# A change to a kernel

A Trainium2 kernel in raw Bass. Each change is traced through the code before it is run; then its result is given, and at the end why.

## The inputs

From the reference program:

~~~python
D_MODEL = 1024
BATCH = 1
SEQ = 512
DEPTH = 2
N_A_LAYERS = DEPTH // 2
N_B_LAYERS = DEPTH - N_A_LAYERS
HGRN_EXPAND = 128
HGRN_HEADS = D_MODEL // HGRN_EXPAND
HGRN_DK = HGRN_EXPAND
HGRN_DV = D_MODEL // HGRN_HEADS
HGRN_CHUNK = 64
MLA_HEADS = 16
MLA_NOPE = 128
MLA_ROPE = 64
MLA_V = 128
MLA_Q_LORA = 256
MLA_KV_LORA = 256
ROPE_THETA = 10000.0
QBLOCK = 128
D_FF = 4 * D_MODEL
EPS = 1e-6
DEPTH_2 = 1
ATT_HEADS = 16
ATT_HEAD_DIM = 64
KV_LATENT = 128
IDX_HEADS = 8
IDX_DIM = 64
TOPK_MAX = 256
Q_BLOCK = 128
REL_BUCKETS = 32
REL_MAX_DIST = 128
SSM_INNER = 2 * D_MODEL
SSM_HEAD_DIM = 64
SSM_HEADS = SSM_INNER // SSM_HEAD_DIM
SSM_GROUPS = 4
SSM_HEADS_PER_GROUP = SSM_HEADS // SSM_GROUPS
SSM_STATE = 128
SSM_CONV = 4
SSM_CHUNK = 128
SSM_XBC = SSM_INNER + 2 * SSM_GROUPS * SSM_STATE
FFN_DIM = 2816
FFN_CONV = 3
IN_COLS = sum(IN_SPLITS)
_drawn_inputs = setup_inputs
def setup_inputs(seed=0):
    out = dict(first_inputs(seed))
    for name, value in second_inputs(seed + 1).items():
        if name != "x":
            out[name + "_2"] = value
    return out
def setup_inputs(seed=0):
    import zlib
    import numpy as np
    out = dict(_drawn_inputs(seed))
    spreads = {}
    factors = {'hgrn_g_norm': 3.061,
     'mla_norm': 8.0,
     'mla_q_norm': 8.0,
     'kv_in_norm': 6.525,
     'kv_norm': 6.883,
     'kv_norm_2': 4.536,
     'conv_ssm_b_2': 7.754,
     'conv_ffn_b_2': 8.0,
     'd_skip_2': 3.829,
     'ssm_norm_2': 4.352,
     'norm_ffn_2': 2.923}
    for name, (base, spread) in spreads.items():
        noise = np.random.default_rng([zlib.crc32(name.encode()), seed]).standard_normal(out[name].shape)
        drawn = base * np.exp(spread * noise) if base else spread * noise
        out[name] = __import__('jax').numpy.asarray(drawn.astype(out[name].dtype))
    for name, factor in factors.items():
        out[name] = (out[name] * factor).astype(out[name].dtype)
    return out
~~~

## The kernel

This version passes the check below. Parts that the changes do not touch are left out, as marked.

~~~python
from contextlib import ExitStack
import numpy as np
import concourse.bass as bass
from concourse import mybir
from concourse.alu_op_type import AluOpType as ALU
ACT = mybir.ActivationFunctionType
AX = mybir.AxisListType
F32 = mybir.dt.float32
F32R = mybir.dt.float32r
I32 = mybir.dt.int32
P = 128
D = 1024
S = 512
KT = D // P
ST = S // P
EPS = 1e-6
NEG = -1e30
TAKEN = -3e38
HEADS = 8
LEVELS = [64, 32, 16, 8, 4, 2, 1]
AHEADS = 16
MLA_SCALE = float(192) ** -0.5
D_FF = 4096
FFN = 2816
FT = FFN // P
TOPK = 128
SLOTS = 4
LOOK = SLOTS - 1
BLK = 8
STREAM = [
# ... lines 31 to 37 left out
TILES = -(-sum(n for _, n in STREAM) // (BLK * SLOTS)) * SLOTS
COLS = [
# ... lines 40 to 46 left out
COL = {}
NCOLS = 0
# ... lines 49 to 51 left out
BUCKETS = 32
DISTS = 3 * P
def build(nc, stream, cols, rope, bucket, w_uk2, w_uv2, x_in, rel_bias, toep_dram, out):
    ctx = ExitStack()
    with ctx:
        BASE = 16512
        def at(name, kb, shape, dt=F32):
            return nc.alloc_sbuf_tensor_at(name, shape, dt, offset=BASE + int(kb * 1024))
        def sem(name):
            return ctx.enter_context(nc.semaphore(name))
        bank = [ctx.enter_context(nc.psum_tensor(f"bank{i}", [P, 512], F32)) for i in range(8)]
        C = at("consts", 0, [P, NCOLS])
        identr, negr = at("ident_r", 206, [P, P], F32R), at("neg_r", 206.5, [P, P], F32R)
        raw = at("w_raw", 12, [P, SLOTS, BLK * P])
        whi = at("w_hi", 28, [P, SLOTS, BLK * P], F32R)
        wlo = at("w_lo", 44, [P, SLOTS, BLK * P], F32R)
        h = at("residual", 60, [P, KT, S])
        xh = at("x_hi", 76, [P, KT, S], F32R)
        xl = at("x_lo", 92, [P, KT, S], F32R)
        sq = at("squares", 108, [P, KT, S])
        rstd = at("rstd", 124, [P, S])
        nt = at("normed", 126, [P, 4, S])
        hsq, sqsum = at("h_squares", 196, [P, 4, S]), at("square_sum", 204, [P, S])
        def col(name, j=0, n=1):
            return C[:, COL[name] + j:COL[name] + j + n]
        ident, ones = col("ident", 0, P), col("ones", 0, P)
        raw_loaded = [sem(f"raw_loaded{s}") for s in range(SLOTS)]
        hi_ready = [sem(f"hi_ready{s}") for s in range(SLOTS)]
        lo_ready = sem("lo_ready")
        slots_free = sem("slots_free")
        pe_step, act_step, dve_step = sem("pe_step"), sem("act_step"), sem("dve_step")
        consts_loaded, extra_loaded, stored = sem("consts_loaded"), sem("extra_loaded"), sem("stored")
        toep_stored, toep_loaded = sem("toep_stored"), sem("toep_loaded")
        def joiner(e, mine, others):
            steps = [0]
            def join():
                steps[0] += 1
                e.drain().then_inc(mine, 1)
                for o in others:
                    e.wait_ge(o, steps[0])
            return join
        block = ctx.enter_context(nc.Block())
        class Flow:
            def __init__(self, name, more=""):
                self.full = sem(name + "_full")
                self.free = sem(name + "_free")
                self.a = sem(name + "_act") if "a" in more else None
                self.b = sem(name + "_dve") if "b" in more else None
                self.c = sem(name + "_gated") if "c" in more else None
        class Norm:
            def __init__(self, src, gain, oh=None, ol=None, o32=None, rstd=rstd, summed=False,
                         known=False):
                self.rs, self.summed, self.known = rstd, summed, known
                self.src, self.gain, self.oh, self.ol, self.o32 = src, gain, oh, ol, o32
                self.tiles0, self.split0, self.norm0 = norm_counts
                norm_counts[0] += 0 if summed or known else len(src)
                norm_counts[1] += len(src) if oh else 0
                norm_counts[2] += 0 if known else 1
                self.lo = norm_lo
        norm_counts = [0, 0, 0]
        norm_sq, norm_sum, norm_rstd = sem("norm_squares"), sem("norm_sum"), sem("norm_rstd")
        norm_tile, norm_hi, norm_lo = sem("norm_tile"), sem("norm_hi"), sem("norm_lo")
        def tiles(t, n, first=0):
            return [t[:, first + j, :] for j in range(n)]
        def gains(name, n):
            return [col(name, j) for j in range(n)]
        def norm_pe(e, n):
            k = len(n.src)
            if n.known:
                return
            if n.summed:
                e.matmul(bank[7][:, :], ones, sqsum[:, :], start=True, stop=True).then_inc(norm_sum, 1)
                return
            for j in range(k):
                e.wait_ge(norm_sq, n.tiles0 + j + 1)
                mm = e.matmul(bank[7][:, :], ones, sq[:, j, :], start=j == 0, stop=j == k - 1)
            mm.then_inc(norm_sum, 1)
        def norm_act(e, n):
            k = len(n.src)
            if not n.known:
                if not n.summed:
                    for j in range(k):
                        e.activation(sq[:, j, :], n.src[j], ACT.Square).then_inc(norm_sq, 1)
                e.wait_ge(norm_sum, n.norm0 + 1)
                e.activation(n.rs[:, :], bank[7][:, :], ACT.Ln, scale=1.0 / (k * P), bias=col("eps"))
                e.drain()
                e.activation(n.rs[:, :], n.rs[:, :], ACT.Exp, scale=-0.5).then_inc(norm_rstd, 1)
            if n.oh is not None:
                for j in range(k):
                    e.wait_ge(norm_tile, n.split0 + j + 1)
                    e.activation(n.oh[j], nt[:, j % 4, :], ACT.Copy).then_inc(norm_hi, 1)
        def norm_dve(e, n):
            k = len(n.src)
            if not n.known:
                e.wait_ge(norm_rstd, n.norm0 + 1)
            if n.oh is None:
                for j in range(k):
                    e.scalar_tensor_tensor(n.o32[j], n.src[j], n.gain[j], n.rs[:, :], ALU.mult, ALU.mult)
                return
            def low(j):
                e.wait_ge(norm_hi, n.split0 + j + 1)
                e.tensor_tensor(n.ol[j], nt[:, j % 4, :], n.oh[j].bitcast(F32),
                                ALU.subtract).then_inc(norm_lo, 1)
            for j in range(k):
                e.scalar_tensor_tensor(nt[:, j % 4, :], n.src[j], n.gain[j], n.rs[:, :],
                                       ALU.mult, ALU.mult).then_inc(norm_tile, 1)
                if j >= 1:
                    low(j - 1)
            low(k - 1)
        class Split:
            def __init__(self, name, src, oh, ol):
                self.src, self.oh, self.ol = src, oh, ol
                self.hi, self.lo, self.split0 = sem(name + "_hi"), sem(name + "_lo"), 0
        def split_act(e, s):
            for src, oh in zip(s.src, s.oh):
                e.activation(oh, src, ACT.Copy).then_inc(s.hi, 1)
        def split_dve(e, s):
            for j, (src, oh, ol) in enumerate(zip(s.src, s.oh, s.ol)):
                e.wait_ge(s.hi, j + 1)
                e.tensor_tensor(ol, src, oh.bitcast(F32), ALU.subtract).then_inc(s.lo, 1)
        hq, hk = at("hgrn_q", 108, [P, HEADS, S]), at("hgrn_k", 124, [P, HEADS, S])
        hb, hv = at("hgrn_logf", 140, [P, HEADS, S]), at("hgrn_v", 156, [P, ST, D])
        hg, ht = at("hgrn_gate", 172, [P, HEADS, S]), at("hgrn_t", 188, [P, HEADS, S])
        hx, hs = at("hgrn_x", 76, [P, HEADS, S]), at("hgrn_scores", 92, [P, HEADS, S])
        htmp = at("hgrn_tmp", 188, [P, 4, S])
        lb, oml = at("hgrn_lb", 204, [P, 8]), at("hgrn_oml", 204.25, [P, 8])
        lbt = at("hgrn_lbt", 204.5, [P, 3, 8])
        ebl = at("hgrn_ebl", 205, [P, HEADS * ST])
        HH = D_FF // P // 2
        uh, ul = at("hidden_hi", 108, [P, HH, S], F32R), at("hidden_lo", 140, [P, HH, S], F32R)
        ur, ut = at("relu", 172, [P, 4, S]), at("relu_sq", 180, [P, 4, S])
        ckv, cq = at("mla_ckv", 134, [P, 2, S]), at("mla_cq", 138, [P, 2, S])
        ckh, ckl = at("mla_ckv_hi", 142, [P, 2, S], F32R), at("mla_ckv_lo", 146, [P, 2, S], F32R)
        cqh, cql = at("mla_cq_hi", 150, [P, 2, S], F32R), at("mla_cq_lo", 154, [P, 2, S], F32R)
        kr, rp = at("mla_k_rope", 158, [P, S]), at("rope_table", 162, [P, 2, S])
        rt = at("rope_tmp", 166, [P, 4, S])
        mo = at("mla_o", 174, [P, AHEADS, S])
        rstd2 = at("rstd_kv", 174, [P, S])
        gk, gq = at("mla_gk", 76, [P, 4, S]), at("mla_gq", 84, [P, 4, S])
        gr, gv = at("mla_gq_rope", 92, [P, 2, S]), at("mla_gv", 96, [P, ST, 4 * P])
        moh, mol = at("mla_o_hi", 76, [P, AHEADS, S], F32R), at("mla_o_lo", 108, [P, AHEADS, S], F32R)
        pr, pt = at("probs", 104, [P, 3, S]), at("probs_t", 110, [P, ST, S])
        mx, nm = at("row_max", 122, [P, 64]), at("neg_max", 122.25, [P, 64])
        rs, ri = at("row_sum", 122.5, [P, 64]), at("row_inv", 122.75, [P, 64])
        AOFF = 28
        pr2, pt2 = at("probs2", 104 + AOFF, [P, 3, S]), at("probs_t2", 110 + AOFF, [P, ST, S])
        tgh, tgl = at("toeplitz_hi", 124, [P, 4, 2 * P], F32R), at("toeplitz_lo", 128, [P, 4, 2 * P], F32R)
        mx2, nm2 = at("row_max2", 122 + AOFF, [P, 64]), at("neg_max2", 122.25 + AOFF, [P, 64])
        rs2, ri2 = at("row_sum2", 122.5 + AOFF, [P, 64]), at("row_inv2", 122.75 + AOFF, [P, 64])
        dq2 = at("dsa_q", 151, [P, 8, S])
        dql, dlo = at("dsa_qlat", 167, [P, 4, S]), at("dsa_lat", 175, [P, 4, S])
        dc, dcn = at("dsa_c", 183, [P, S]), at("dsa_c_nat", 185, [P, ST, P])
        dsm = at("dsa_selected", 187, [P, ST, S], F32R)
        tp = at("toeplitz", 108, [P, AHEADS, 2 * P])
        dnat = at("small_nat", 204, [P, ST, P])
        dqi, dki = at("dsa_qidx", 132, [P, 4, S]), at("dsa_kidx", 140, [P, S])
        dsmall, dcraw = at("dsa_small", 142, [P, S]), at("dsa_craw", 144, [P, S])
        dre = at("dsa_relu", 167, [P, 4, S])
        dsc, dwk = at("dsa_score", 175, [P, 3, S]), at("dsa_work", 126, [P, 3, S])
        dm8 = at("dsa_max8", 181, [P, 3, 8])
        drow = at("dsa_bias_row", 181.25, [AHEADS, DISTS])
        wuk, wuv = at("dsa_wuk", 195, [P, 8, P]), at("dsa_wuv", 199, [P, AHEADS, 64])
        boh, rb = at("bucket_onehot", 146, [BUCKETS, DISTS]), at("rel_bias", 147.5, [BUCKETS, AHEADS])
        ath, atl = at("att_hi", 108, [P, 8, S], F32R), at("att_lo", 124, [P, 8, S], F32R)
        mg = at("merged", 188, [P, 8, S])
        gsig = at("gate_sig", 140, [P, 4, S])
        xbc = at("ssm_xbc", 108, [P, 24, S])
        xs = xbc
        cu, ca = at("conv_in", 156, [P, 2, S + 4]), at("conv_acc", 160.25, [P, 4, S])
        cs = at("conv_sig", 168.25, [P, 2, S])
        sdt, sad = at("ssm_dt", 156, [P, ST, 32]), at("ssm_adt", 156.5, [P, ST, 32])
        sac, sat = at("ssm_acum", 157, [P, ST, 32]), at("ssm_atot", 157.5, [P, ST, 32])
        sds, scd = at("ssm_decay_states", 158, [P, ST, 32]), at("ssm_chunk_decay", 158.5, [P, ST, 32])
        sam = at("ssm_a", 159, [P, 32])
        sah, sal = at("ssm_acum_t_hi", 159.25, [32, S], F32R), at("ssm_acum_t_lo", 204, [32, S], F32R)
        sxn, sbn = at("ssm_x_nat", 161.25, [P, ST, S]), at("ssm_b_nat", 169.25, [P, ST, P])
        scb = at("ssm_cb", 171.25, [P, ST, P])
        sgt = [[at("ssm_g00", 173.25, [P, S]), at("ssm_g01", 175.25, [P, S])],
               [at("ssm_g10", 183.25, [P, S]), at("ssm_g11", 169.25, [P, S])]]
        sst, sxd = at("ssm_state", 177.25, [P, 3, S]), at("ssm_xd", 183.25, [P, S])
        sz = at("ssm_softplus", 177.25, [P, 6, P])
        sea = [at("ssm_exp_a0", 185.25, [P, S]), at("ssm_exp_a1", 10, [P, S])]
        gss = at("gate_ssm", 140, [P, 8, S])
        zt = at("z_tmp", 156, [P, 4, S])
        zsum, zsq = at("y_square_sum", 164, [P, 4, S]), at("y_squares", 172, [P, 4, S])
        grs = at("y_rstd", 180, [P, 4, S])
        yh, yl = at("y_hi", 76, [P, 16, S], F32R), at("y_lo", 156, [P, 16, S], F32R)
        fh, fl = at("ffn_hi", 108, [P, FT, S], F32R), at("ffn_lo", 152, [P, FT, S], F32R)
        fu, fa = at("ffn_in", 196, [P, S + 4]), at("ffn_gate", 198.25, [P, S])
        fv, fs = at("ffn_val", 200.25, [P, S]), at("ffn_sig", 202.25, [P, S])
        @block.sync
        def _(e):
            e.dma_start(C[:, :], cols).then_inc(consts_loaded, 16)
            e.dma_start(h[:, :, :], x_in).then_inc(consts_loaded, 16)
            for s in range(SLOTS):
                e.dma_start(raw[:, s, :], stream[s]).then_inc(raw_loaded[s], 16)
            with e.Fori(1, TILES // SLOTS) as i:
                for s in range(SLOTS):
                    e.wait_ge(lo_ready, SLOTS * i + (s + 1 - SLOTS))
                    e.dma_start(raw[:, s, :], stream[SLOTS * i + s]).then_inc(raw_loaded[s], 16)
        @block.gpsimd
        def _(e):
            def may_cast(s, turn, tile):
                e.wait_ge(raw_loaded[s], 16 * turn + 16)
                e.wait_ge(slots_free, tile + 1)
            def cast(s):
                e.dma_start(whi[:, s, :], raw[:, s, :]).then_inc(hi_ready[s], 16)
            def low(s, turn):
                e.wait_ge(hi_ready[s], 16 * turn + 16)
                e.tensor_tensor(wlo[:, s, :], raw[:, s, :], whi[:, s, :].bitcast(F32),
                                ALU.subtract).then_inc(lo_ready, 1)
            for s in range(2):
                may_cast(s, 0, s)
                cast(s)
            last = TILES // SLOTS - 1
            with e.Fori(0, last) as i:
                for s in range(SLOTS):
                    n = (s + 2) % SLOTS
                    may_cast(n, i + (s + 2) // SLOTS, SLOTS * i + (s + 2))
                    low(s, i)
                    cast(n)
            for s in range(SLOTS):
                if s < 2:
                    may_cast(s + 2, last, SLOTS * last + s + 2)
                low(s, last)
                if s < 2:
                    cast(s + 2)
        flow = {n: Flow(n, more) for n, more in (
            ("hgrn_q", "a"), ("hgrn_f", "a"), ("hgrn_g", "a"), ("hgrn_o", "a"), ("mlp0_up0", "ab"),
            ("mlp0_down0", ""), ("mlp0_up1", "ab"), ("mlp0_down1", "a"), ("kv", ""), ("dq", ""),
            ("mla_o", "a"), ("mlp1_up0", "ab"), ("mlp1_down0", ""), ("mlp1_up1", "ab"),
            ("mlp1_down1", "a"), ("dsa_in", ""), ("dsa_q", ""), ("att_out", ""), ("g_att", "a"),
            ("xbc", "ab"), ("z", "ab"), ("g_ssm", ""), ("ssm_out", ""), ("w_out", "a"),
            ("ffn_up", "abc"), ("ffn_down", "a"))}
        def weight_reader(e):
            pos = [0]
            class Reader:
                fresh = False
                def block(self, i=None, stride=0):
                    s, b = (pos[0] // BLK) % SLOTS, pos[0] % BLK
                    if b == 0:
                        tile = pos[0] // BLK
                        e.wait_ge(lo_ready, (tile + 1) if i is None else stride * i + (tile + 1))
                        self.fresh = True
                    pos[0] += 1
                    return whi[:, s, b * P:(b + 1) * P], wlo[:, s, b * P:(b + 1) * P]
                def at_tile_start(self, mm):
                    if self.fresh:
                        mm.then_inc(slots_free, 1)
                        self.fresh = False
                def tile(self):
                    s = (pos[0] // BLK) % SLOTS
                    for _ in range(BLK):
                        self.block()
                    return s
                def skip(self, n):
                    pos[0] += n
            return Reader()
        def product(e, w, out, rh, rl, first, last, i=None, stride=0):
            wh, wl = w.block(i, stride)
            mm = e.matmul(out, wh, rh, start=first, stop=False)
            w.at_tile_start(mm)
            e.matmul(out, wh, rl, start=False, stop=False)
            return e.matmul(out, wl, rh, start=False, stop=last)
        def linear_pe(e, w, f, rh, rl, kb, mt, body, source=None, banks=4):
            iters = mt // body
            def tiles_of(i):
                for m in range(body):
                    e.wait_ge(f.free, (m + 1) if i is None else body * i + (m + 1))
                    for k in range(kb):
                        if source is not None and m == 0:
                            e.wait_ge(source.lo, source.split0 + k + 1)
                        mm = product(e, w, bank[m % banks][:, :], rh[:, k, :], rl[:, k, :],
                                     k == 0, k == kb - 1, i, body * kb // BLK)
                    mm.then_inc(f.full, 1)
            if iters == 1:
                tiles_of(None)
            else:
                with e.Fori(0, iters) as i:
                    tiles_of(i)
                w.skip((iters - 1) * body * kb)
        def looped(e, mt, body, step):
            with e.Fori(0, mt // body) as i:
                for m in range(body):
                    step(body * i + m, m)
        norms = {
            "hgrn": Norm(tiles(h, 8), gains("hgrn_norm", 8), tiles(xh, 8), tiles(xl, 8)),
            "mlp0": Norm(tiles(h, 8), gains("mlp_norm0", 8), tiles(xh, 8), tiles(xl, 8), summed=True),
            "kv": Norm(tiles(h, 8), gains("kv_in_norm", 8), tiles(xh, 8), tiles(xl, 8), summed=True),
            "ckv": Norm(tiles(ckv, 2), gains("kv_norm", 2), tiles(ckh, 2), tiles(ckl, 2), rstd=rstd2),
            "mla": Norm(tiles(h, 8), gains("mla_norm", 8), tiles(xh, 8), tiles(xl, 8), known=True),
            "cq": Norm(tiles(cq, 2), gains("q_norm", 2), tiles(cqh, 2), tiles(cql, 2)),
            "mlp1": Norm(tiles(h, 8), gains("mlp_norm1", 8), tiles(xh, 8), tiles(xl, 8), summed=True),
            "final": Norm(tiles(h, 8), gains("final_norm", 8), o32=tiles(h, 8), summed=True),
            "mix": Norm(tiles(h, 8), gains("norm_mix", 8), tiles(xh, 8), tiles(xl, 8)),
            "c2": Norm([dcraw[:, :]], gains("kv_norm2", 1), o32=[dc[:, :]]),
        }
        split_mo = Split("s_mo", tiles(mo, 16), tiles(moh, 16), tiles(mol, 16))
        split_att = Split("s_att", tiles(dq2, 8), tiles(ath, 8), tiles(atl, 8))
        split_y = Split("s_y", tiles(xs, 16), tiles(yh, 16), tiles(yl, 16))
        split_mg = Split("s_mg", tiles(mg, 8), tiles(xh, 8), tiles(xl, 8))
        norms["ffn"] = Norm(tiles(h, 8), gains("norm_ffn", 8), tiles(xh, 8), tiles(xl, 8), summed=True)
        norms["last"] = Norm(tiles(h, 8), gains("norm_final", 8), o32=tiles(h, 8), summed=True)
        split_og = Split("s_og", tiles(hk, 8), tiles(xh, 8), tiles(xl, 8))
        v_full = sem("v_full")
        lvl_diff, lvl_exp = sem("lvl_diff"), sem("lvl_exp")
        lvl_x, lvl_mm = sem("lvl_x"), sem("lvl_mm")
        st_pe, st_dve = sem("state_pe"), sem("state_dve")
        og_sq, og_sum, og_r = sem("og_sq"), sem("og_sum"), sem("og_r")
        og_t, og_hi = sem("og_t"), sem("og_hi")
        at_s, at_m, at_e = sem("scores_full"), sem("neg_max_ready"), sem("exp_done")
        at_p, at_t, at_c = sem("probs_ready"), sem("probs_t_full"), sem("probs_t_copied")
        at_o, at_oc = sem("attn_out_full"), sem("attn_out_copied")
        ix_full, ix_relu, ix_used = sem("idx_full"), sem("idx_relu"), sem("idx_used")
        flip_full = sem("flip_full")
        y_sum, y_rstd = sem("y_sum"), sem("y_rstd")
        sg_sel, sg_sub, sg_exp = sem("ssm_rows_full"), sem("ssm_diff"), sem("ssm_exp")
        sg_g, sg_y, sg_yd = sem("ssm_g_ready"), sem("ssm_y_full"), sem("ssm_y_done")
        def chunk(c):
            return slice(c * P, (c + 1) * P)
        def four(x):
            return x.rearrange("p (c t) -> p c t", c=ST)
        def to_four(x):
            return x.unsqueeze(1).broadcast_to([P, ST, P])
        def heads_out(x, n):
            return x.unsqueeze(2).broadcast_to([P, n, 64])
        mla = dict(p=pr, pt=pt, mx=mx, nm=nm, rs=rs, ri=ri, scale=MLA_SCALE, first=0)
        dsa = dict(p=pr2, pt=pt2, mx=mx2, nm=nm2, rs=rs2, ri=ri2, scale=1.0, first=64)
        ITEMS = 16
        def attention_pe(e, a, g, scores, value):
            n0 = a["first"] + ITEMS * g
            h0 = n0 // 4
            def out_product(hh):
                e.wait_ge(at_c, n0 + 4 * hh + 4)
                if hh >= 2:
                    e.wait_ge(at_oc, h0 + hh - 1)
                for k in range(ST):
                    mm = e.matmul(bank[5 + hh % 2][:, k * P:], value(hh, k), a["pt"][:, k, k * P:],
                                  start=k == 0, stop=k == ST - 1)
                mm.then_inc(at_o, 1)
            for n in range(ITEMS + 2):
                if n < ITEMS:
                    if n >= 3:
                        e.wait_ge(at_e, n0 + n - 2)
                    scores(n // 4, n % 4, bank[n % 3]).then_inc(at_s, 1)
                m = n - 2
                if m >= 4 and m % 4 == 0:
                    out_product(m // 4 - 1)
                if m >= 0:
                    e.wait_ge(at_p, n0 + m + 1)
                    if m >= 2:
                        e.wait_ge(at_c, n0 + m - 1)
                    for k in range(m % 4 + 1):
                        mm = e.transpose(bank[3 + m % 2][:, chunk(k)], a["p"][:, m % 3, chunk(k)], ident)
                    mm.then_inc(at_t, 1)
            out_product(3)
        def attention_act(e, a, g, logits):
            n0 = a["first"] + ITEMS * g
            h0 = n0 // 4
            for n in range(ITEMS + 2):
                if n < ITEMS:
                    w = (n % 4 + 1) * P
                    q = (n0 + n) % 64
                    e.wait_ge(at_m, n0 + n + 1)
                    if n >= 3:
                        e.wait_ge(at_t, n0 + n - 2)
                    e.activation(a["p"][:, n % 3, 0:w], logits(n)[:, 0:w], ACT.Exp, scale=a["scale"],
                                 bias=a["nm"][:, q:q + 1],
                                 accum_out=a["rs"][:, q:q + 1]).then_inc(at_e, 1)
                m = n - 2
                if m >= 0:
                    i = m % 4
                    e.wait_ge(at_t, n0 + m + 1)
                    if i == 0 and m >= 4:
                        e.wait_ge(at_o, h0 + m // 4)
                    e.activation(a["pt"][:, 0:i + 1, chunk(i)],
                                 bank[3 + m % 2][:, 0:(i + 1) * P].rearrange("p (k q) -> p k q", q=P),
                                 ACT.Copy).then_inc(at_c, 1)
        def attention_dve(e, a, g, logits, out):
            n0 = a["first"] + ITEMS * g
            h0 = n0 // 4
            def copy_out(hh):
                e.wait_ge(at_o, h0 + hh + 1)
                e.tensor_copy(out(hh), bank[5 + hh % 2][:, :]).then_inc(at_oc, 1)
            for n in range(ITEMS + 1):
                if n < ITEMS:
                    w = (n % 4 + 1) * P
                    q = (n0 + n) % 64
                    e.wait_ge(at_s, n0 + n + 1)
                    src = logits(e, n)
                    e.reduce_max(a["mx"][:, q:q + 1], src[:, 0:w], axis=AX.X)
                    e.drain()
                    e.tensor_scalar(a["nm"][:, q:q + 1], a["mx"][:, q:q + 1], -a["scale"], None,
                                    ALU.mult).then_inc(at_m, 1)
                m = n - 1
                if m >= 0:
                    w = (m % 4 + 1) * P
                    q = (n0 + m) % 64
                    e.wait_ge(at_e, n0 + m + 1)
                    e.reciprocal(a["ri"][:, q:q + 1], a["rs"][:, q:q + 1])
                    e.drain()
                    e.tensor_scalar(a["p"][:, m % 3, 0:w], a["p"][:, m % 3, 0:w], a["ri"][:, q:q + 1],
                                    None, ALU.mult).then_inc(at_p, 1)
                if n >= 7 and (n - 7) % 4 == 0:
                    copy_out((n - 7) // 4)
            copy_out(3)
        def half(x, L, part):
            return x[:, 4 * part:4 * part + 4, :].rearrange("p h (n u l) -> p (h n) u l", u=2, l=L)
        @block.tensor
        def _(e):
            join = joiner(e, pe_step, (act_step, dve_step))
            w = weight_reader(e)
            e.drain().then_inc(slots_free, LOOK)
            e.wait_ge(consts_loaded, 32)
            def norm(name):
                norm_pe(e, norms[name])
                join()
            def lin(name, rh, rl, kb, mt, body, source=None):
                linear_pe(e, w, flow[name], rh, rl, kb, mt, body, source)
                join()
            def norm_lin(norm_name, name, mt, body):
                norm_pe(e, norms[norm_name])
                linear_pe(e, w, flow[name], xh, xl, 8, mt, body, norms[norm_name])
                join()
            join()
            join()
            norm_lin("hgrn", "hgrn_q", 8, 4)
            lin("hgrn_f", xh, xl, 8, 8, 4)
            lin("hgrn_g", xh, xl, 8, 8, 4)
            for k in range(8):
                s = w.tile()
                wh, wl = whi[:, s, :], wlo[:, s, :]
                for t in range(ST):
                    for n in range(2):
# ... lines 486 to 540 left out
            def mlp(n):
                for k in range(2):
                    if k == 0:
                        norm_lin(f"mlp{n}", f"mlp{n}_up0", 16, 4)
                    else:
                        lin(f"mlp{n}_up1", xh, xl, 8, 16, 4)
                    lin(f"mlp{n}_down{k}", uh, ul, 16, 8, 4)
# ... lines 548 to 552 left out
            for g in range(4):
# ... lines 554 to 564 left out
                s = w.tile()
                for k in range(2):
                    off = 512 * k
                    for t in range(ST):
                        o = bank[4 + t][:, :]
                        mm = e.matmul(o, ckh[:, k, chunk(t)], whi[:, s, off:off + 512], start=k == 0, stop=False)
                        w.at_tile_start(mm)
                        e.matmul(o, ckl[:, k, chunk(t)], whi[:, s, off:off + 512], start=False, stop=False)
                        e.matmul(o, ckh[:, k, chunk(t)], wlo[:, s, off:off + 512], start=False, stop=k == 1)
                join()
                join()
                def scores(j, i, b):
                    n = (i + 1) * P
                    r = slice(64 * (j % 2), 64 * (j % 2) + 64)
                    e.matmul(b[:, 0:n], gq[:, j, chunk(i)], gk[:, j, 0:n], start=True, stop=False)
                    e.matmul(b[:, 0:n], gr[r, j // 2, chunk(i)], kr[r, 0:n], start=False, stop=False)
                    return e.matmul(b[:, chunk(i)], identr[:, :], negr[:, :], start=False, stop=True)
# ... lines 582 to 618 left out
                def scores(j, i, b):
                    n = (i + 1) * P
                    near = b[:, max(i - 1, 0) * P:n]
                    t = slice(P if i == 0 else 0, 2 * P)
                    e.matmul(b[:, 0:n], dql[:, j, chunk(i)], dc[:, 0:n], start=True, stop=False)
                    e.matmul(b[:, 0:n], identr[:, :], dsm[:, i, 0:n], start=False, stop=False)
                    e.matmul(near, identr[:, :], tgh[:, j, t], start=False, stop=False)
                    return e.matmul(near, identr[:, :], tgl[:, j, t], start=False, stop=True)
# ... lines 627 to 659 left out
                def rows(p):
                    if p >= 2:
                        e.wait_ge(sg_exp, 3 * (4 * g + p - 1))
                    hh = 8 * g + 2 * p
                    for q in range(2):
                        sel = identr[0:32, hh + q:hh + q + 1].broadcast_to([32, P])
                        o = bank[2 * (p % 2) + q][:, :]
                        e.matmul(o, sel, sah[:, :], start=True, stop=False)
                        mm = e.matmul(o, sel, sal[:, :], start=False, stop=True)
                    mm.then_inc(sg_sel, 1)
# ... lines 670 to 697 left out
            lin("ffn_down", fh, fl, FT, 8, 8)
            norm("last")
        @block.scalar
        def _(e):
            join = joiner(e, act_step, (pe_step, dve_step))
            e.wait_ge(consts_loaded, 32)
            def norm(name, alone=True):
                norm_act(e, norms[name])
                if alone:
                    join()
            def gate(name, mt, dst):
                f = flow[name]
                def step(m, j):
                    e.wait_ge(f.full, m + 1)
                    e.wait_ge(f.free, m + 1)
                    e.activation(dst[:, j, :], bank[j][:, :], ACT.Sigmoid).then_inc(f.a, 1)
                looped(e, mt, 4, step)
                join()
            def squares(name):
                f = flow[name]
                def step(m, j):
                    e.wait_ge(f.free, m + 5)
                    e.activation(hsq[:, j, :], h[:, m, :], ACT.Square).then_inc(f.a, 1)
                looped(e, 8, 4, step)
                join()
            def copies(name, outs, scale=1.0):
                f = flow[name]
                for m, places in enumerate(outs):
                    e.wait_ge(f.full, m + 1)
                    for k, (rows, dst) in enumerate(places):
                        mm = e.activation(dst, bank[m % 4][rows, :], ACT.Copy, scale=scale)
                    mm.then_inc(f.free, 1)
                join()
            def whole(dst):
                return [(slice(0, P), dst)]
# ... lines 733 to 787 left out
                    def step(m, j):
                        e.wait_ge(f.full, m + 1)
                        e.wait_ge(f.b, m + 1)
                        e.activation(ur[:, j, :], bank[j][:, :], ACT.Relu).then_inc(f.free, 1)
                        e.drain()
                        e.activation(uh[:, m, :], ur[:, j, :], ACT.Square).then_inc(f.a, 1)
# ... lines 794 to 827 left out
            def step(m, j):
                e.wait_ge(f.full, m + 1)
                e.activation(dq2[:, m, :], bank[j][:, :], ACT.Copy, scale=0.125).then_inc(f.free, 1)
# ... lines 831 to 869 left out
            def step_att(m, j):
                e.wait_ge(f.full, m + 1)
                e.activation(mg[:, m, :], bank[j][:, :], ACT.Copy).then_inc(f.free, 1)
# ... lines 873 to 876 left out
            def step_conv(m, j):
                e.wait_ge(fx.full, m + 1)
                e.wait_ge(fx.b, m + 1)
                e.activation(cu[:, j % 2, 3:3 + S], bank[j][:, :], ACT.Copy).then_inc(fx.free, 1)
                e.wait_ge(fx.b, m + 3)
                e.activation(cs[:, j % 2, :], ca[:, j, :], ACT.Sigmoid).then_inc(fx.a, 1)
# ... lines 883 to 914 left out
            def step_z(m, j):
                e.wait_ge(fz.a, 2 * m + 1)
                e.activation(zsq[:, j, :], zt[:, j, :], ACT.Sigmoid).then_inc(fz.b, 1)
                e.wait_ge(fz.a, 2 * m + 2)
                e.activation(zsq[:, j, :], xbc[:, m, :], ACT.Square).then_inc(fz.b, 1)
# ... lines 920 to 927 left out
            def step_gss(m, j):
                e.wait_ge(f2.full, m + 1)
                e.activation(gss[:, m, :], bank[j][:, :], ACT.Sigmoid).then_inc(f2.free, 1)
# ... lines 931 to 937 left out
            ff = flow["ffn_up"]
            with e.Fori(0, FT // 2) as i:
                for r in range(2):
                    m, pair = 4 * i + 2 * r, 2 * i + r
# ... lines 942 to 949 left out
            squares("ffn_down")
            norm("last")
            e.dma_start(out, h[:, :, :]).then_inc(stored, 16)
            e.wait_ge(stored, 16)
        @block.vector
        def _(e):
# ... lines 956 to 960 left out
            def norm(name, alone=True):
                norm_dve(e, norms[name])
                if alone:
                    join()
            def gated(name, mt, put):
                f = flow[name]
                def step(m, j):
                    e.wait_ge(f.a, m + 1)
                    put(m, j).then_inc(f.free, 1)
                looped(e, mt, 4, step)
                join()
# ... lines 972 to 976 left out
                def step(m, j):
                    e.wait_ge(f.full, m + 1)
                    tt(h[:, m, :], bank[j][:, :], h[:, m, :], ALU.add).then_inc(f.free, 1)
                    if sums:
                        e.drain()
                        e.wait_ge(f.a, m + 1)
                        tt(sqsum[:, :], sqsum[:, :], hsq[:, j, :], ALU.add)
# ... lines 984 to 1013 left out
            def level_exponents(n, part):
                L = LEVELS[n]
                x, b = half((hx, ht)[n % 2], L, part), half(hb, L, part)
                mid = b[:, :, 0, L - 1:L].broadcast_to([P, 4 * S // (2 * L), L])
                tt(x[:, :, 1, :], b[:, :, 1, :], mid, ALU.subtract)
                tt(x[:, :, 0, :], mid, b[:, :, 0, :], ALU.subtract).then_inc(lvl_diff, 1)
            def place_level(n, part):
                e.wait_ge(lvl_mm, 2 * n + part + 3)
                e.drain()
                for hh in range(4 * part, 4 * part + 4):
                    e.copy_predicated(four(hs[:, hh, :]), to_four(col("levels", n * P, P).bitcast(I32)),
                                      four(bank[hh][:, :]))
# ... lines 1026 to 1031 left out
            for n in range(len(LEVELS)):
                L = LEVELS[n]
# ... lines 1034 to 1082 left out
                    def step(m, j):
                        e.wait_ge(f.free, m + 5)
                        tt(ut[:, j, :], ur[:, j, :], ur[:, j, :], ALU.mult)
                        e.drain()
                        e.wait_ge(f.a, m + 1)
                        tt(ul[:, m, :], ut[:, j, :], uh[:, m, :].bitcast(F32), ALU.subtract).then_inc(f.b, 1)
# ... lines 1089 to 1091 left out
            def rotate(x, swapped, o, t):
                tt(rt[:, t, :], x, rp[:, 0, :], ALU.mult)
                tt(o, swapped, rp[:, 1, :], ALU.mult)
                e.drain()
                tt(o, rt[:, t, :], o, ALU.add)
# ... lines 1097 to 1166 left out
            def convolve(dst, src, taps, name, nt_, m):
                ts(dst, src[:, 0:S], C[:, bass.ds(COL[name] + m, 1)], C[:, bass.ds(COL[name + "_b"] + m, 1)],
                   ALU.mult, ALU.add)
                for k in range(1, taps):
                    e.drain()
                    last = stt(dst, src[:, k:k + S], C[:, bass.ds(COL[name] + k * nt_ + m, 1)], dst,
                               ALU.mult, ALU.add)
                return last
            fx = flow["xbc"]
            e.memset(cu[:, :, 0:3], 0.0)
            e.drain().then_inc(fx.b, 2)
            def step_conv(m, j):
                e.wait_ge(fx.free, m + 5)
                convolve(ca[:, j, :], cu[:, j % 2, :], 4, "conv_ssm", 24, m).then_inc(fx.b, 1)
                e.wait_ge(fx.a, m + 1)
                tt(xbc[:, m, :], ca[:, j, :], cs[:, j % 2, :], ALU.mult)
            looped(e, 24, 4, step_conv)
            join()
            def z3(k):
                return sz[:, k, :].rearrange("p (c n) -> p c n", n=32)
# ... lines 1187 to 1227 left out
                def by_head(x):
                    return x.rearrange("p (n d) -> p n d", d=64)
# ... lines 1230 to 1249 left out
                def differences(p):
                    n, hh = 4 * g + p, 8 * g + 2 * p
                    if p >= 2:
                        e.wait_ge(sg_y, n - 1)
                    e.wait_ge(sg_sel, n + 1)
                    for q in range(2):
                        tt(four(sgt[p % 2][q][:, :]), four(bank[2 * (p % 2) + q][:, :]),
                           sac[:, :, hh + q:hh + q + 1].broadcast_to([P, ST, P]), ALU.subtract)
                    e.drain()
                    for q in range(2):
                        x = sgt[p % 2][q]
                        ts(x[:, :], x[:, :], 0.0, None, ALU.min).then_inc(sg_sub, 1)
                def take_y(p):
                    n = 4 * g + p
                    x, ea = xbc[:, n, :], sea[p % 2]
                    e.wait_ge(sg_y, n + 1)
                    e.wait_ge(sg_exp, 3 * n + 3)
                    tt(ea[:, P:S], bank[5 + 2 * (p % 2)][:, P:S], ea[:, P:S], ALU.mult)
                    stt(x, x, col("d_skip", n), bank[4 + 2 * (p % 2)][:, :], ALU.mult, ALU.add)
                    e.drain()
                    tt(x[:, P:S], x[:, P:S], ea[:, P:S], ALU.add).then_inc(sg_yd, 1)
# ... lines 1271 to 1284 left out
            e.memset(zsum[:, :, :], 0.0)
            with e.Fori(0, 4) as i:
                for j in range(4):
                    m = 4 * i + j
# ... lines 1289 to 1303 left out
            def step_out(m, j):
                e.wait_ge(fo.full, m + 1)
                tt(sq[:, j, :], bank[j][:, :], gss[:, m, :], ALU.mult)
                e.drain()
                tt(mg[:, m, :], mg[:, m, :], sq[:, j, :], ALU.add).then_inc(fo.free, 1)
# ... lines 1309 to 1315 left out
            e.drain().then_inc(ff.b, 1)
            with e.Fori(0, FT // 2) as i:
                for r in range(2):
                    m, pair = 4 * i + 2 * r, 2 * i + r
# ... lines 1320 to 1331 left out
            residual("ffn_down")
            norm("last")
def blocks(w):
    k, m = w.shape[0] // P, w.shape[1] // P
    return w.reshape(k, P, m, P).transpose(2, 0, 1, 3).reshape(k * m, P, P)
def row_blocks(w):
    k, m = w.shape[0] // P, w.shape[1] // P
    return w.reshape(k, P, m, P).transpose(0, 2, 1, 3).reshape(k * m, P, P)
def weight_stream(a):
# ... lines 1341 to 1344 left out
    def mlp(n):
        up, down = a["mlp_w_up"][n], a["mlp_w_down"][n]
        hf = D_FF // 2
        for k in range(2):
            out.extend([blocks(up[:, k * hf:(k + 1) * hf]), blocks(down[k * hf:(k + 1) * hf])])
# ... lines 1350 to 1373 left out
    s = np.concatenate(out)
    s = np.concatenate([s, np.zeros((TILES * BLK - s.shape[0], P, P), s.dtype)])
    return np.ascontiguousarray(s.reshape(TILES, BLK, P, P).transpose(0, 2, 1, 3)).reshape(TILES, P, BLK * P)
def columns(a):
    c = np.zeros((P, NCOLS), np.float32)
    def put(name, x, rows=P):
        c[:rows, COL[name]:COL[name] + x.shape[1]] = x
# ... lines 1381 to 1386 left out
    put("restart", np.tile((np.arange(S) % P != 0).astype(np.float32), (P, 1)))
# ... lines 1388 to 1392 left out
    def feat(x):
        return x.reshape(-1, P).T
# ... lines 1395 to 1405 left out
    put("dt_bias", np.tile(a["dt_bias_2"][0], (P, 1)))
    put("a_log", np.tile(a["a_log_2"][0], (P, 1)))
    put("conv_ssm", feat(a["conv_ssm_w_2"][0].reshape(-1)))
    def pairs(x):
        return x.reshape(-1, 2, FT, P).transpose(0, 2, 1, 3).reshape(-1)
# ... lines 1411 to 1413 left out
def rope_rows():
    f = (np.float32(10000.0) ** (-np.arange(32, dtype=np.float32) / np.float32(32))).astype(np.float32)
    ang = np.arange(S, dtype=np.float32)[None, :] * f[:, None]
    cos, sin = np.cos(ang).astype(np.float32), np.sin(ang).astype(np.float32)
    return np.stack([np.concatenate([cos, cos, cos, cos]), np.concatenate([-sin, sin, -sin, sin])], 1)
def bucket_rows():
    dist = np.maximum(255 - np.arange(DISTS), 0)
    large = 16 + (np.log(np.maximum(dist, 1).astype(np.float32) / np.float32(16)).astype(np.float32)
                  / np.float32(np.log(8.0)) * np.float32(16)).astype(np.int32)
    b = np.where(dist < 16, dist, np.minimum(large, 31))
    one = (np.arange(BUCKETS)[:, None] == b[None, :]).astype(np.float32)
    one[31] -= 1.0
    return one
def kernel(**inputs):
    import concourse.bacc as bacc
    from concourse.bass_utils import run_bass_kernel_spmd
    a = {k: np.asarray(v) for k, v in inputs.items()}
    arrays = {
        "stream": weight_stream(a),
        "cols": columns(a),
        "rope": rope_rows(),
# ... lines 1435 to 1441 left out
    args = [nc.dram_tensor(n, x.shape, F32, kind="ExternalInput").ap() for n, x in arrays.items()]
    toep = nc.dram_tensor("bias_by_distance", (AHEADS, DISTS), F32, kind="Internal").ap()
    out = nc.dram_tensor("out", (P, KT, S), F32, kind="ExternalOutput").ap()
# ... lines 1445 to 1449 left out
~~~

## The check

Each version is built for the chip and then run in the instruction-level simulator with its race detector on. The run must end, and the outputs must be finite and agree with the reference within bounds. A version can fail by a data race, a semaphore race, a deadlock, NaN or inf, wrong values, a read of memory that it has not written, or a refusal by the build. The simulator fills memory that was never written with NaN and refuses most reads of bytes that still belong to an earlier tile.

## Change 1, to the kernel above

~~~diff
--- before.py
+++ after.py
@@ -251,31 +251,23 @@
                     e.dma_start(raw[:, s, :], stream[SLOTS * i + s]).then_inc(raw_loaded[s], 16)
         @block.gpsimd
         def _(e):
-            def may_cast(s, turn, tile):
+            def cast(s, tile):
+                e.wait_ge(slots_free, tile + 1)
+                e.dma_start(whi[:, s, :], stream[tile]).then_inc(hi_ready[s], 16)
+            def low(s, turn):
                 e.wait_ge(raw_loaded[s], 16 * turn + 16)
-                e.wait_ge(slots_free, tile + 1)
-            def cast(s):
-                e.dma_start(whi[:, s, :], raw[:, s, :]).then_inc(hi_ready[s], 16)
-            def low(s, turn):
                 e.wait_ge(hi_ready[s], 16 * turn + 16)
                 e.tensor_tensor(wlo[:, s, :], raw[:, s, :], whi[:, s, :].bitcast(F32),
                                 ALU.subtract).then_inc(lo_ready, 1)
-            for s in range(2):
-                may_cast(s, 0, s)
-                cast(s)
-            last = TILES // SLOTS - 1
-            with e.Fori(0, last) as i:
+            for s in range(LOOK):
+                cast(s, s)
+            with e.Fori(0, TILES // SLOTS - 1) as i:
                 for s in range(SLOTS):
-                    n = (s + 2) % SLOTS
-                    may_cast(n, i + (s + 2) // SLOTS, SLOTS * i + (s + 2))
                     low(s, i)
-                    cast(n)
+                    cast((s + LOOK) % SLOTS, SLOTS * i + (s + LOOK))
+            cast(SLOTS - 1, TILES - 1)
             for s in range(SLOTS):
-                if s < 2:
-                    may_cast(s + 2, last, SLOTS * last + s + 2)
-                low(s, last)
-                if s < 2:
-                    cast(s + 2)
+                low(s, TILES // SLOTS - 1)
         flow = {n: Flow(n, more) for n, more in (
             ("hgrn_q", "a"), ("hgrn_f", "a"), ("hgrn_g", "a"), ("hgrn_o", "a"), ("mlp0_up0", "ab"),
             ("mlp0_down0", ""), ("mlp0_up1", "ab"), ("mlp0_down1", "a"), ("kv", ""), ("dq", ""),
~~~

### Trace

1. The diff, hunk by hunk.
 - `may_cast` goes. Its wait on `raw_loaded[s]` moves into `low`; its wait on `slots_free` moves into `cast`.
 - `cast` now takes `(s, tile)` and its DMA source changes from SBUF `raw[:, s, :]` to DRAM `stream[tile]`. Destination `whi[:, s, :]` and semaphore `hi_ready[s]` stay.
 - The prologue issues `LOOK` = 3 casts instead of 2.
 - The loop body becomes `low(s, i)`, then `cast((s + 3) % 4, 4*i + s + 3)`.
 - The epilogue is one cast of tile `TILES - 1` into slot 3, then four lows.

2. Indices and slots. Let N = `TILES // SLOTS`.
 - The prologue casts tiles 0, 1, 2 into slots 0, 1, 2.
 - At i=0 the loop casts tile 3 to slot 3, tile 4 to slot 0, tile 5 to slot 1 and tile 6 to slot 2.
 - At i=10 it casts tiles 43, 44, 45, 46 to slots 3, 0, 1, 2.
 - At the last trip, i=N-2, s=3 gives tile 4N-2, slot 2. The epilogue casts 4N-1 to slot 3.
 Every tile is cast once, slot = tile mod 4, and the largest register-held index is 4N-2, inside `stream`. The sync engine's own `stream[SLOTS * i + s]` over `Fori(1, N)` reaches 4N-1.

3. Is the new operand legal? `whi` is F32R and `stream` is an F32 DRAM tensor. The Trainium skill's DMA page says that a float32r destination always casts and that a casting DMA must be issued from GpSimd; this one is on `e` of `@block.gpsimd`. The shape matches: sync already moves `stream[...]` into `raw[:, s, :]`, [P, 1024], and `whi[:, s, :]` has the same shape. Source rows are contiguous runs of 4 KiB over 128 partitions. An operand beginning at a 4 KiB multiple inside `whi` is element aligned.

4. Are the values the same? Formerly hi was the rounding of `raw`, itself a copy of `stream[tile]`. Now hi is the rounding of `stream[tile]`. `low` subtracts `whi` from `raw`, so both must hold the same tile. At turn i and slot s, `raw` holds tile 4i+s after `raw_loaded[s]` reaches 16i+16, and `whi` holds 4i+s after `hi_ready[s]` reaches 16i+16. Both waits stand in `low` ahead of `e.tensor_tensor(wlo[:, s, :], ...)`. The DRAM source is an external input that no printed line writes, so its read needs no wait.

5. Can a cast overwrite `whi` while TensorE reads it? TensorE gives 3 at the start through `e.drain().then_inc(slots_free, LOOK)`, and then 1 with the first matmul of each tile. Cast of tile t waits `slots_free` >= t+1, which for t >= 3 is the completion of the first matmul of tile t-3.
 - t=3: value 4, first matmul of tile 0; slot 3 has had no reader.
 - t=4: value 5, first matmul of tile 1. The tensor page states that matmuls complete in program order, so all of tile 0's are done and slot 0 is free.
 - t=43: value 44, first matmul of tile 40, so tile 39 in slot 3 is finished.
 The extra prologue cast, tile 2, waits for 3, met by the initial increment, and its slot is untouched.

6. Can that same cast overtake GpSimd's own `low` reading `whi`? Queue position does not make the earlier tensor_tensor complete before a DMA writes. For t=4, slot 0, the reader is `low(0, 0)`. The first matmul of tile 1 needed `lo_ready` >= 2, hence lows 0 and 1 complete. For t=43 the matmul of tile 40 needed `lo_ready` >= 41, which covers low of tile 39. Ordered through TensorE.

7. `wlo` is written by `low(t)`. It follows in program order the passed wait of cast t, `slots_free` >= t+1, so TensorE has finished with `wlo` of tile t-4.

8. Can sync overwrite `raw` under a reader? The reload of tile t waits `lo_ready` >= t-3, the completion of low of tile t-4. Cast no longer reads `raw`, so `low` is its sole reader. For t=4 the wait is 1, after `low(0,0)`. Fewer hazards than before.

9. Do semaphores shared by successive DMAs mix? The DMA page warns that two DMAs in flight on one semaphore can satisfy a wait early. Three casts can now be outstanding, but they use three different `hi_ready`. For slot 0: tile 0's cast is waited for in `low(0,0)`; tile 4's is issued at i=0, s=1, later. For slot 3: tile 3's cast is waited for at i=0, s=3, and tile 7's comes at i=1, s=0. One in flight per semaphore. `raw_loaded[0]`: the second load waits `lo_ready` >= 1, and that low first waited for 16, so one in flight here too.

10. Does waiting inside `cast` ahead of the next `low` create a cycle? New order: `low(t)`, wait `slots_free` >= t+4, cast t+3, `low(t+1)`. Cast t+3 needs tile t's first matmul, which needs `lo_ready` >= t+1, given by `low(t)` just issued. In the old order, `may_cast` of tile t+3 waited for the same t+4 immediately before `low(t+1)`. So each low stands behind exactly the same `slots_free` value as before. TensorE readers in left-out lines therefore see the same supply of lows.

11. First trip: could lows start without data? `low(0,0)` waits for `raw_loaded[0]` >= 16, from sync's initial four loads, which depend on no weight event. No cycle.

12. Last trip and padding: the final cast waits `slots_free` >= TILES. TensorE reaches 3+U for U used tiles. `TILES` rounds up to a multiple of four tiles, so at most three are unused and U >= TILES-3 suffices. The old epilogue ended on the same value: s=1 gives tile 4*last+3. The `STREAM` counts are left out, but the rounding bounds the padding whatever they are.

13. Final lows: `low(0..3, N-1)` wait 16N on each semaphore. `hi_ready[3]` has had casts 3, 7, ..., 4N-1, which is N of them, so 16N; slot 0 has 0, 4, ..., 4N-4, also N. Tile 4N-4 comes from i=N-2, s=1. Counts agree.

14. Is the third outstanding software-generated DMA a limit? The skill ties a hang to too many descriptors in the Pool carveout. Each cast here covers 128 contiguous rows of 4 KiB, a plain pattern, against two such outstanding before. The skill gives no count that three would exceed, leaving a small residual risk.

15. Weighing: no fault was met. The riskiest new access is the DRAM-sourced write of `whi[:, s, :]`, issued one cast earlier relative to its low. It is closed by `e.wait_ge(slots_free, tile + 1)`, with TensorE's `lo_ready` wait carrying GpSimd's own reads. Residual doubt lies in the builder's handling of a register-indexed casting DMA on GpSimd. The forecast is a pass.

Verdict before the run: it passes the check (chance of passing: 91 in 100).

### Result

The version deadlocked.

~~~text
DeadlockException: Deadlock detected!
simulate(): machine quiescent with 40 timeline(s) still parked — deadlock:
  core 0 I-14871: parked on SemWait { wait: SyncWait { sync_type: semaphore, id: 97, ant_name: Some("barrier_Pool_Activation_PE_DVE_SP_release"), wait_mode: sem_ge_imm, wait_value: Some(1), wait_reg: None }, receive_overhead_ns: 0 }
  core 0 I-14995: parked on SemWait { wait: SyncWait { sync_type: semaphore, id: 199, ant_name: Some("ffn_down_free"), wait_mode: sem_ge_reg, wait_value: None, wait_reg: Some("Activation_tmp_10568") }, receive_overhead_ns: 4 }
  core 0 I-15128: parked on SemWait { wait: SyncWait { sync_type: semaphore, id: 198, ant_name: Some("ffn_down_full"), wait_mode: sem_ge_reg, wait_value: None, wait_reg: Some("DVE_tmp_14829") }, receive_overhead_ns: 11 }
  core 0 I-296: parked on SemWait { wait: SyncWait { sync_type: semaphore, id: 109, ant_name: Some("slots_free"), wait_mode: sem_ge_imm, wait_value: Some(376), wait_reg: None }, receive_overhead_ns: 8 }
  core 0 I-7928: parked on SemWait { wait: SyncWait { sync_type: semaphore, id: 108, ant_name: Some("lo_ready"), wait_mode: sem_ge_imm, wait_value: Some(373), wait_reg: None }, receive_overhead_ns: 29 }
[cut]
~~~

## Trying a fix

The `slots_free` wait for 376 is GpSimd's: `cast(SLOTS - 1, TILES - 1)` waits for `tile + 1`, so `TILES` is 376. The `lo_ready` wait for 373 is TensorE's, for tile 372. The loop's 93 trips issue 372 lows, so `lo_ready` stops at 372. TensorE has begun tiles 0 to 371, so `slots_free` stops at 3 + 372 = 375. The missing increment needs `low(0, TILES // SLOTS - 1)`, which the change places behind the cast. The Activation and DVE waits on `ffn_down` follow from this; the message is cut after TensorE's. The loop keeps the order `low(t)`, then cast t+3; the epilogue breaks it. The repair must issue the low of tile 372 before the cast of 375; lowering the wait would unguard slot 3.

~~~diff
--- before.py
+++ after.py
@@ -266,7 +266,8 @@
                     low(s, i)
                     cast((s + LOOK) % SLOTS, SLOTS * i + (s + LOOK))
-            cast(SLOTS - 1, TILES - 1)
             for s in range(SLOTS):
                 low(s, TILES // SLOTS - 1)
+                if s == 0:
+                    cast(SLOTS - 1, TILES - 1)
         flow = {n: Flow(n, more) for n, more in (
             ("hgrn_q", "a"), ("hgrn_f", "a"), ("hgrn_g", "a"), ("hgrn_o", "a"), ("mlp0_up0", "ab"),
~~~

With the low of tile 372 issued first, `lo_ready` reaches 373, TensorE's first matmul of tile 372 raises `slots_free` to 376, and the last cast proceeds. The remaining lows follow, with tile 375's after its cast. No semaphore count, buffer or overwrite guard changes. The prologue's three casts are covered by the initial three increments. The deadlock could have hidden a late race or value error, but 372 tiles already took the same path, so a pass is likely. Chance of passing: 94 in 100.

The patched version passed the check.

The run confirms that `low` of tile 372 had to precede the cast of 375. It ended without a deadlock, and no second fault showed; the patched version was not run on a chip. The patch cures the fault and gives up nothing: the third prologue cast, the DRAM source and the lookahead of three stay, and no wait was added or loosened. The prologue and the loop already keep the order and need no mending.

## Why change 1 failed

Between engines that feed each other, a wait must stand behind every increment of its own engine that leads to it, directly or through another engine. By the code's counts, the cast of tile t+3 needs `low` of tile t first. The passing kernel's epilogue kept this: its `low(s, last)` at s = 0 ran before the `may_cast` at s = 1. The hang page lists unsatisfiable semaphore waits as a cause; a chip would hang too (not run).

The trace in hindsight. Step 10 went wrong. It wrote the new order as "`low(t)`, wait `slots_free` >= t+4, cast t+3, `low(t+1)`" and took it for the whole program, though it holds only inside the `Fori`. At the seam, low of tile 371 is followed by the cast of 374, then the epilogue's cast of 375, with no low of 372 between. Its claim that each low stands behind "exactly the same `slots_free` value as before" fails there: low of 372 stood behind 375 and in the failing version stands behind 376. The patched version puts it behind 375 again.

Step 12 compared only the final value and missed that the old epilogue reached it after low of tile 4N-4. Its used-tile count is not sufficient, since the first matmul of that tile needs that low. Step 13's totals agree, but its final lows are never reached in the failing version. Step 15's "no fault was met" rests on steps 10 and 12 and falls with them.

To carry over. When the order or the lookahead of a producer loop changes, write out the instructions across the seams into and out of the loop, and check for each wait there that every instruction of the same engine on which it depends, directly or through another engine, comes earlier.
